# A change to a kernel

A Trainium2 kernel in raw Bass. Each change is traced through the code before it is run; then its result is given, and at the end why.

## The inputs

From the reference program:

~~~python
D_MODEL = 1024
BATCH = 1
SEQ = 256
DEPTH = 2
HEAD_DIM = 64
N_HEADS_A = 8
N_HEADS_B = 8
N_KV_B = 2
GQA_GROUP = N_HEADS_B // N_KV_B
DILATED_BRANCHES = ((128, 1), (512, 4), (2048, 16))
SWA_WINDOW = 128
BLK = 128
ROPE_THETA = 10000.0
D_FF = 3584
N_EXPERTS = 8
TOP_K = 2
RMS_EPS = 1e-5
WIDTH_A = N_HEADS_A * HEAD_DIM
WIDTH_B = N_HEADS_B * HEAD_DIM
KV_WIDTH_B = N_KV_B * HEAD_DIM
MIX_WIDTH = WIDTH_A + WIDTH_B
IN_SIZES = (WIDTH_A, WIDTH_A, WIDTH_A, WIDTH_B, KV_WIDTH_B, KV_WIDTH_B)
IN_WIDTH = sum(IN_SIZES)
IN_SPLITS = tuple(int(c) for c in np.cumsum(IN_SIZES)[:-1])
N_DENSE = (DEPTH + 1) // 2
N_MOE = DEPTH // 2
DEPTH_2 = 1
CTX_LEN = 256
GRID_W = 64
N_HEADS = 8
D_ATTN = N_HEADS * 2 * HEAD_DIM
D_HYENA = D_MODEL
SHORT_CONV = 3
FILTER_EMB = 33
FILTER_ORDER = 64
DECAY_TARGET = 1e-2
FAST_DECAY_PCT = 0.3
SLOW_DECAY_PCT = 1.5
D_FF_2 = 2816
Q_BLOCK = 128
N_MOD = 9
N_PROJ = 3 * D_HYENA + 3 * D_ATTN + 2 * D_MODEL
EPS = 1e-6
_drawn_inputs = setup_inputs
def setup_inputs(seed=0):
    out = dict(first_inputs(seed))
    for name, value in second_inputs(seed + 1).items():
        if name != "x":
            out[name + "_2"] = value
    return out
def setup_inputs(seed=0):
    import zlib
    import numpy as np
    out = dict(_drawn_inputs(seed))
    spreads = {}
    factors = {'mix_norm_a': 3.757,
     'mix_norm_b': 3.913,
     'sinks': 4.783,
     'ffn_norm': 3.191,
     'final_norm': 2.795,
     'b_ada_2': 3.733,
     'norm_g_2': 4.8,
     'hy_conv_b_2': 36.881,
     'filt_b1_2': 4.479,
     'filt_b2_2': 4.377,
     'filt_b3_2': 3.135,
     'filt_freq_2': 8.0,
     'lambda_k1_2': 24.632,
     'subln_g_2': 64.0,
     'lambda_q2_2': 3.835,
     'lambda_k2_2': 6.613}
    for name, (base, spread) in spreads.items():
        noise = np.random.default_rng([zlib.crc32(name.encode()), seed]).standard_normal(out[name].shape)
        drawn = base * np.exp(spread * noise) if base else spread * noise
        out[name] = jnp.asarray(drawn.astype(out[name].dtype))
    for name, factor in factors.items():
        out[name] = (out[name] * factor).astype(out[name].dtype)
    return out
~~~

## The kernel

This version passes the check below. Parts that the changes do not touch are left out, as marked.

~~~python
import math
from contextlib import ExitStack
import numpy as np
import concourse.bass as bass
from concourse import mybir
F32 = mybir.dt.float32
F32R = mybir.dt.float32r
I32 = mybir.dt.int32
U32 = mybir.dt.uint32
ALU = mybir.AluOpType
ACT = mybir.ActivationFunctionType
X = mybir.AxisListType.X
P = 128
SEQ = 256
D = 1024
KC = D // P
TILES = SEQ // P
# ... lines 18 to 23 left out
BW = 512
FB = 256
NB1 = FF // FB
NB2 = FF2 // FB
NADA = 9 * D // BW
# ... lines 29 to 36 left out
def shape_constants():
    L = SEQ
    parts = {}
    parts["ident"] = np.eye(P)
# ... lines 41 to 71 left out
    tt = t[:, None]
# ... lines 73 to 109 left out
def build(nc, t, out, AT1, N1, AT2, N2):
    ctx = ExitStack()
    with ctx:
# ... lines 113 to 118 left out
        hT = sb("hT", [P, KC, SEQ])
        hcT = sb("hcT", [P, KC, SEQ])
        xn = sb("xn", [P, TILES, D])
        ringA = sb("ringA", [P, 2, KC, BW])
        ringB = sb("ringB", [P, 2, FB // P, D])
# ... lines 124 to 128 left out
        modT = sb("modT", [P, 6, KC, 2])
        adaS = sb("adaS", [P, 3, 2, KC])
        cT = sb("cT", [P, KC, 32])
        arow = sb("arow", [P, 2, BW])
        sinkr = sb("sinkr", [P, 2, 8])
        rout = sb("rout", [P, KC, NE])
        sg = sb("sg", [P, 2, FB])
        hh = sb("hh", [P, 2, FB])
# ... lines 137 to 149 left out
        with nc.sbuf_tensor("arena", [P, AR_N], F32) as arena:
            pass
        with nc.sbuf_tensor("xs", [P, 2, KC, SEQ], F32R) as xs:
            pass
        SHARED = 2 * KC * P + TILES * P * 3 + TILES * NE
        sb("below", [P, SHARED])
        xgs = sb("xgs", [P, 2, KC, P], F32R)
        As = sb("As", [P, 2, 2, KC // 2, BW], F32R)
        Bs = sb("Bs", [P, FB // P, 2, D], F32R)
        hds = sb("hds", [P, 2, 2, FB // P, P], F32R)
# ... lines 160 to 173 left out
        S = [ar(11776, 4, 384), ar(16896, 4, 384)]
        PT = ar(13312, 4, 384)
        O = ar(14848, TILES, D)
        xgT = ar(0, KC, P)
# ... lines 178 to 189 left out
        x0T, uT = ar(H0, KC, SEQ), ar(H0 + 2048, KC, SEQ)
# ... lines 191 to 195 left out
        qT2 = ar(6144 + 256, KC, SEQ)
        kT2 = ar(8192 + 256, KC, 2 * SEQ)
# ... lines 198 to 204 left out
        def kv_dst(tt, n, cols):
            return kraw[:, tt, n * BW:n * BW + cols] if n < 2 else V2[:, tt, (n - 2) * BW:(n - 2) * BW + cols]
# ... lines 207 to 209 left out
        ps = ctx.enter_context(nc.psum_tensor("ps", [P, 8, 512], F32))
# ... lines 211 to 216 left out
        ident = k1("ident")
# ... lines 218 to 223 left out
        tile_done = sem("tile_done")
# ... lines 225 to 229 left out
        nrm_std, nrm_xn, nt_tp, nt_act, nt_dve = (sem(n) for n in ("nrm_std", "nrm_xn", "nt_tp", "nt_act", "nt_dve"))
        pj_act, pj_dve = sem("pj_act"), sem("pj_dve")
        silu_done, h_ready, tp_done, hdT_ready, down_done, acc_free = (sem(n) for n in ("silu_done", "h_ready", "tp_done", "hdT_ready", "down_done", "acc_free"))
        A_high, A_split = sem("A_high"), sem("A_split")
        B_high, B_low = sem("B_high"), sem("B_low")
        hd_high = sem("hd_high")
# ... lines 236 to 253 left out
        A_LANDED, TILES_THROUGH, landed, through = [], [], [[0, 0], [0, 0]], 0
# ... lines 255 to 263 left out
        def proj(name, nb, tiles=2, by="both"):
# ... lines 265 to 267 left out
            ja += {"both": nb * tiles // 2, "act": nb * tiles, "dve": 0}[by]
            jd += {"both": nb * tiles // 2, "dve": nb * tiles, "act": 0}[by]
        def ffn(name, nb, times=1):
# ... lines 271 to 302 left out
        call = {n: i for i, n in enumerate(NORMS)}
        XR = {n: i + 1 for i, n in enumerate(["out0", "dense", "out1", "moe", "final", "ff0c", "ff0x", "mixer", "ff1"])}
        SQ = {n: i + 1 for i, n in enumerate(["attn0", "mix0", "ffn0", "attn1", "mix1", "ff0c", "ffn1", "final", "ff0x", "ff0c_out", "mixc",
                                              "ff0x_out", "mixx", "wo_out", "ff1", "ff1_out"])}
        COL_OF = {m: j for j, m in enumerate((0, 1, 3, 4, 6, 7))}
# ... lines 308 to 314 left out
        def pairs(eng, nb, first=0, straight=False):
            lo, hi = first // 2, nb // 2
            if straight:
                for n in range(2 * lo, 2 * hi):
                    yield n, n // 2, n % 2
            elif hi - lo > 1:
                with eng.Fori(lo, hi) as i:
                    for u in range(2):
                        yield i * 2 + u, i, u
            elif hi - lo == 1:
                for u in range(2):
                    yield 2 * lo + u, lo, u
            if nb % 2:
                yield nb - 1, nb // 2, 0
        def blocks(eng, nb, body, head=1):
            m = (nb - 1) // 2
            for i in range(head):
                body(i, 0, False)
                body(i, 1, False)
            with eng.Fori(head, m) as i:
                body(i, 0, False)
                body(i, 1, False)
            for n in range(2 * m, nb):
# ... lines 338 to 343 stand in the diff
            return not isinstance(v, int) or v > 0
        def emptied(p, i, u, tt):
            T = p["tiles"]
            if p["by"] == "both":
                return (pj_act, i * T + (T // 2 * u + tt // 2 + 1 + p["ja"])) if tt % 2 == 0 else (pj_dve, i * T + (T // 2 * u + tt // 2 + 1 + p["jd"]))
            if p["by"] == "act":
                return pj_act, i * (2 * T) + (T * u + tt + 1 + p["ja"])
            return pj_dve, i * (2 * T) + (T * u + tt + 1 + p["jd"])
        class Chain:
            def __init__(self, eng, sm):
                self.eng, self.sm, self.n = eng, sm, 0
            def done(self, ins):
                ins.then_inc(self.sm, 1)
                self.n += 1
                self.eng.wait_ge(self.sm, self.n)
        block = ctx.enter_context(nc.Block())
        @block.sync
        def _(sp):
            w2d = lambda ap: ap.rearrange("(k p) n -> p k n", p=P)
            def half_free(a, h):
                if a - 2 in SPLIT:
                    sp.wait_ge(A_split, 2 * SPLIT[a - 2] + h + 1)
                elif h == 0:
                    sp.wait_ge(A_lo_free, a - 1)
                else:
                    sp.wait_ge(tile_done, TILES_THROUGH[a - 2])
            def load_A(a, n, w, width=BW, first=0):
                v = w2d(w)
                for h in range(2):
# ... lines 373 to 375 left out
                    sp.dma_start(ringA[:, a % 2, sl, 0:width], v[:, sl, bass.ds(n * BW + first, width)]).then_inc(A_full[a % 2][h], 16)
# ... lines 377 to 379 left out
            def load_ffn(p, wg, wu, wd, e=0):
                nb = p["nb"]
                vd = wd.rearrange("(k p) n -> p k n", p=P)
                def A(n, i, u):
                    a0 = p["a"] + u
                    for h in range(2):
                        if isinstance(i, int) and i == 0 and a0 - 2 not in SPLIT:
                            half_free(a0, h)
                        else:
                            sp.wait_ge(A_split, e * (2 * nb) + i * 4 + (2 * (p["q"] + u) - 3 + h))
                        sl = slice(4 * h, 4 * h + 4)
                        sp.dma_start(ringA[:, a0 % 2, sl, 0:FB], w2d(wg)[:, sl, bass.ds(n * FB, FB)]).then_inc(A_full[a0 % 2][h], 16)
                        sp.dma_start(ringA[:, a0 % 2, sl, FB:BW], w2d(wu)[:, sl, bass.ds(n * FB, FB)]).then_inc(A_full[a0 % 2][h], 16)
# ... lines 393 to 417 left out
            def load_experts(p, wg, wu, wd):
                nb = p["nb"]
                def A(e, i, u):
                    n, a0 = i * 2 + u, p["a"] + u
                    g, up = wg(e), wu(e)
                    for h in range(2):
                        if isinstance(e, int) and isinstance(i, int) and i == 0:
                            half_free(a0, h)
                        else:
                            sp.wait_ge(A_split, e * (2 * nb) + i * 4 + (2 * (p["q"] + u) - 3 + h))
                        sl = slice(4 * h, 4 * h + 4)
                        sp.dma_start(ringA[:, a0 % 2, sl, 0:FB], w2d(g)[:, sl, bass.ds(n * FB, FB)]).then_inc(A_full[a0 % 2][h], 16)
                        sp.dma_start(ringA[:, a0 % 2, sl, FB:BW], w2d(up)[:, sl, bass.ds(n * FB, FB)]).then_inc(A_full[a0 % 2][h], 16)
# ... lines 431 to 463 left out
            for l in range(2):
                wi = t["w_in"][l * D:(l + 1) * D, :]
                p = ph[f"in{l}"]
                for n in range(5):
                    load_A(p["a"] + n, n, wi, FB if n == 4 else BW)
# ... lines 469 to 488 left out
            for n, nm in enumerate(("filt_b1_2", "filt_b2_2", "filt_b3_2", "filt_freq_2")):
# ... lines 490 to 494 left out
            sp.wait_ge(i_used, KC)
            for n, nm in enumerate(("lambda_q1_2", "lambda_k1_2", "lambda_q2_2", "lambda_k2_2")):
# ... lines 497 to 510 left out
        def _(pe):
            mm = nc.tensor.matmul
            tr = nc.tensor.transpose
            def norm(c):
                for k in range(KC):
# ... lines 516 to 520 left out
                    for tt in range(TILES):
                        last = tr(ps[:, 2 + k % 2, tt * P:(tt + 1) * P], xn[:, tt, k * P:(k + 1) * P], ident)
# ... lines 523 to 526 left out
            def project(p, lhs, bank=lambda u, tt: 4 + 2 * u + tt, last_cols=BW, between=None):
                nb, T = p["nb"], p["tiles"]
                if p["ja"]:
                    pe.wait_ge(pj_act, p["ja"])
                    pe.wait_ge(pj_dve, p["jd"])
                for n, i, u in pairs(pe, nb, straight=not p["ja"]):
                    a0 = p["a"] + u
                    cols = last_cols if nb % 2 and isinstance(n, int) and n == nb - 1 else BW
                    for tt in range(T):
                        if not (isinstance(n, int) and n < 2):
                            pe.wait_ge(*emptied(p, i - 1, u, tt))
                        for k in range(KC):
                            if tt == 0 and k % 4 == 0:
                                pe.wait_ge(A_full[a0 % 2][k // 4], i * 16 + A_LANDED[a0])
                            m = mm(ps[:, bank(u, tt), 0:cols], lhs(tt, k), ringA[:, a0 % 2, k, 0:cols], start=k == 0, stop=k == KC - 1)
                            if tt == T - 1 and k == 3:
                                m.then_inc(A_lo_free, 1)
                        m.then_inc(tile_done, 1)
                    if between and n == 0:
                        between()
            def feed(p, lhs, T, e=0, ready=None, xsm=None, after=None, head=1, leads=True, drains=True):
# ... lines 548 to 587 stand in the diff
                                for half in range(2):
                                    m = mm(ps[:, 4 + 2 * tt + half, :], hds[:, buf, l, q, :], Bs[:, q, r, half * 512:(half + 1) * 512],
                                           start=first and q == 0 and n == 0, stop=q == 1 and n == 2, skip_group_check=True)
                        m.then_inc(down_done, 2 // T)
                def body(i, u, last):
                    lead = leads and isinstance(i, int) and i == 0 and u == 0
                    prev = (i, 0) if u else (i - 1, 1)
                    gu(i, u, 0)
                    if not lead:
                        turn(*prev)
                    gu(i, u, 1)
                    if not lead:
                        down(*prev)
                    if after and isinstance(i, int):
                        after(2 * i + u)
                    if last and drains:
                        turn(i, u)
                        down(i, u)
                blocks(pe, nb, body, head)
            moe = ph["moe"]
            def gather(e):
                pe.wait_ge(sel_ready, e + 1)
                if not isinstance(e, int) or e >= 2:
                    pe.wait_ge(added, 2 * e - 2)
                for half in range(2):
                    for k in range(4):
                        for tt in range(TILES):
                            o = (4 * half + k) * P
                            last = mm(ps[:, 6 + half, k * P:(k + 1) * P], xn[:, tt, o:o + P], sel[:, tt, :], start=tt == 0, stop=tt == TILES - 1)
                    last.then_inc(gathered, 1)
            def scatter(e, tt):
                if tt == 0:
                    pe.wait_ge(selgT_ready, e + 1)
                    pe.wait_ge(acc_free, e + (moe["f"] + 1))
                    if not isinstance(e, int) or e < NE - 1:
                        pe.wait_ge(xg_ready, 2 * e + 4)
                if tt or isinstance(e, int) and e == NE - 1:
                    pe.wait_ge(added, 2 * e + tt)
                for half in range(2):
                    last = mm(ps[:, 6 + half, :], selgT[:, tt, :], ye[:, half * 512:(half + 1) * 512], start=True, stop=True)
                last.then_inc(mixed_back, 1)
            def expert(e):
                first, final = isinstance(e, int) and e == 0, isinstance(e, int) and e == NE - 1
                def after(n):
                    if n in (2, 3) and not first:
                        scatter(e - 1, n - 2)
                    if n == NB1 - 2:
                        pe.wait_ge(selg_ready, e + 1)
                        for tt in range(TILES):
                            last = tr(ps[:, 3, tt * P:(tt + 1) * P], selg[:, tt, :], ident)
# ... lines 638 to 641 left out
            def spread_row(n):
                m, half = n // 2, n % 2
                pe.wait_ge(row_copied, n + 1)
                if m in COL_OF:
# ... lines 646 to 648 left out
                    for k in range(4):
                        last = mm(ps[:, 1, 2 * k:2 * k + 2], arow[:, n % 2, k * P:(k + 1) * P], both_rows, start=True, stop=True)
                    last.then_inc(spread, 1)
                else:
                    for q, (g, who) in enumerate(GATE_OF[m]):
                        pe.wait_ge(spread_copied, units_before(n) + q)
                        mm(ps[:, 1, :], k1("pick")[:, who * P:(who + 1) * P], arow[:, n % 2, :], start=True, stop=True).then_inc(spread, 1)
            def modulation(l, j):
# ... lines 657 to 662 left out
                for k in range(KC):
# ... lines 664 to 666 left out
                    m = mm(ps[q:q + 32, 1, :], cT[:, k, :], ringA[:, a0 % 2, k, :], start=k < 4, stop=k >= 4)
                    if k == 3:
                        m.then_inc(A_lo_free, 1)
                m.then_inc(tile_done, 1)
            def heads(l):
# ... lines 672 to 676 left out
                def turn_heads(c):
# ... lines 678 to 681 left out
                    for tt in range(TILES):
                        last = tr(ps[:, qk_bank(c), tt * P:(tt + 1) * P], qr[:, tt, c * P:(c + 1) * P], ident)
                    last.then_inc(qt_tp, 1)
                def scores(g):
# ... lines 686 to 688 left out
                    for j in range(4):
                        cq, ck, o, _ = head(4 * g + j)
                        mm(ps[:, 4 + j, 0:P], qkT[o:o + HD, cq, 0:P], qkT[o:o + HD, ck, 0:P], start=True, stop=True)
                        last = mm(ps[:, 4 + j, P:384], qkT[o:o + HD, cq, P:SEQ], qkT[o:o + HD, ck, :], start=True, stop=True)
                    last.then_inc(sc_done, 1)
                def turn_weights(g):
                    gi = 4 * l + g
                    pe.wait_ge(e_ready, gi + 1)
                    for j in range(4):
                        if 4 * gi + j >= 2:
                            pe.wait_ge(pt_act if j % 2 == 0 else pt_dve, 2 * gi + j // 2)
                        for q in range(3):
                            last = tr(ps[:, 2 + j % 2, q * P:(q + 1) * P], S[g % 2][:, j, q * P:(q + 1) * P], ident)
                        last.then_inc(pt_done, 1)
                def values(g):
# ... lines 704 to 706 left out
                    for j in range(4):
                        v = head(4 * g + j)[3]
                        pe.wait_ge(pt_act if j % 2 == 0 else pt_dve, 2 * gi + j // 2 + 1)
                        mm(ps[:, 0, j * P:j * P + HD], PT[:, j, 0:P], qkv[:, 0, v:v + HD], start=True, stop=True)
                        mm(ps[:, 0, j * P + HD:j * P + P], PT[:, j, P:2 * P], qkv[:, 0, v:v + HD], start=True, stop=False)
                        last = mm(ps[:, 0, j * P + HD:j * P + P], PT[:, j, 2 * P:3 * P], qkv[:, 1, v:v + HD], start=False, stop=True)
# ... lines 713 to 744 left out
            split_stream = lambda l, tt, k: xs[:, l, k, tt * P:(tt + 1) * P]
# ... lines 746 to 748 left out
            for g in range(3):
                r = VROWS[g]
                last = tr(ps[:, 2, g * P:g * P + r], vst[0:r, g, :], ident[0:r, 0:r])
            last.then_inc(vt_done, 1)
            for l in range(2):
                norm(call[f"attn{l}"])
                norm_ready(call[f"attn{l}"])
                project(ph[f"in{l}"], stream, last_cols=FB)
# ... lines 757 to 765 left out
                if l == 0:
                    feed(ph["dense"], split_stream, 2, ready=1, xsm=xs_split)
            pe.wait_ge(rows_in, 16 * 3)
            for tt in range(TILES):
                for k in range(KC):
                    last = mm(ps[:, 0, tt * NE:(tt + 1) * NE], stream(tt, k), rout[:, k, :], start=k == 0, stop=k == KC - 1)
# ... lines 772 to 774 left out
            mm(ps[:, 0, c0:c0 + NE], before, chosen[:, 0, :], start=True, stop=True)
            mm(ps[:, 0, c0 + NE:c0 + 2 * NE], before, chosen[:, 1, :], start=True, stop=False)
            mm(ps[:, 0, c0 + NE:c0 + 2 * NE], ones, chosen[:, 0, :], start=False, stop=True)
            for tt in range(TILES):
                last = mm(ps[:, 0, c0 + 2 * NE:c0 + 3 * NE], ones, chosen[:, tt, :], start=tt == 0, stop=tt == TILES - 1)
# ... lines 780 to 793 left out
            feed(ph["ff0c"], split_stream, 2, ready=2 * ph["ff0c"]["xc"] + 1, xsm=xs_split)
            norm(call["ff0x"])
            feed(ph["ff0x"], split_stream, 2, ready=2 * ph["ff0x"]["xc"] + 1, xsm=xs_split)
# ... lines 797 to 802 left out
            for j in range(3):
# ... lines 804 to 807 left out
                mm(ps[0:64, 0, 0:SEQ], flt[0:kk, 64 * j:64 * j + 64], rhs, start=True, stop=True).then_inc(f_mm, 1)
            pe.wait_ge(f_sin, 3)
            for tt in range(TILES):
                if tt:
                    pe.wait_ge(f_h, tt)
                for q in range(4):
                    last = mm(ps[:, 4 + q, :], flt[0:64, 256 + tt * P:256 + (tt + 1) * P],
# ... lines 815 to 817 left out
            for c in range(KC):
                for tt in range(TILES):
                    last = mm(ps[:, 0, c:c + 1], ha[:, tt, c * P:(c + 1) * P], ones[:, 0:1], start=tt == 0, stop=tt == TILES - 1)
# ... lines 821 to 823 left out
            for q in range(10):
# ... lines 825 to 828 left out
                for tt in range(TILES):
                    last = mm(ps[:, 4 + q % 4, :], dft[:, tt, colof[fc]:colof[fc] + P], src[:, tt, half * 512:(half + 1) * 512],
# ... lines 831 to 835 left out
            for n, i, u in pairs(pe, 6, straight=True):
                a0 = p["a"] + u
                for j in range(4):
                    if not (isinstance(n, int) and n == 0):
                        pe.wait_ge(z_used, i * 8 + (4 * u + j - 3))
                    for k in range(KC):
                        if j == 0 and k % 4 == 0:
                            pe.wait_ge(A_full[a0 % 2][k // 4], i * 16 + A_LANDED[a0])
                        m = mm(ps[:, 4 + j, 0:SEQ], ringA[:, a0 % 2, k, j * P:(j + 1) * P], hT[:, k, :], start=k == 0, stop=k == KC - 1)
                        if j == 3 and k == 3:
                            m.then_inc(A_lo_free, 1)
                    m.then_inc(tile_done, 1)
            pe.wait_ge(z_used, 24)
            for tt in range(TILES):
                for half in range(2):
# ... lines 851 to 853 left out
                    for c in range(4):
                        last = tr(ps[:, 2 + q % 2, c * P:(c + 1) * P], uT[:, 4 * half + c, tt * P:(tt + 1) * P], ident)
                    last.then_inc(ut_tp, 1)
            pe.wait_ge(ut_copied, 4)
            for half in range(2):
                if half:
                    pe.wait_ge(y_ready, 1)
                for fc in range(4):
                    for tt in range(TILES):
                        last = mm(ps[:, 4 + fc, :], dft[:, tt, fc * P:(fc + 1) * P], utok[:, tt, half * 512:(half + 1) * 512],
# ... lines 864 to 866 left out
            for c in range(KC):
# ... lines 868 to 871 left out
                for fc in range(4):
                    last = mm(ps[:, c % 2, 0:SEQ], Y[:, fc, c * P:(c + 1) * P], idft[:, fc, :], start=fc == 0, stop=fc == 3)
                last.then_inc(i_mm, 1)
            pe.wait_ge(i_used, KC)
            project(ph["hyo"], lambda tt, k: uT[:, k, tt * P:(tt + 1) * P])
            project(ph["q2"], stream)
            project(ph["kv2"], both, bank=lambda u, tt: 4 * (1 - u) + tt)
            pe.wait_ge(pj_act, ph["gt2"]["ja"])
            pe.wait_ge(pj_dve, ph["gt2"]["jd"])
            for c in range(KC):
                for who in range(3):
# ... lines 883 to 886 left out
                    for tt in range(TILES):
                        src = qraw[:, tt, c * P:(c + 1) * P] if who == 0 else kraw[:, 2 * (who - 1) + tt, c * P:(c + 1) * P]
                        last = tr(ps[:, 2 + q % 2, tt * P:(tt + 1) * P], src, ident)
# ... lines 890 to 892 left out
            def scores(n):
# ... lines 894 to 896 left out
                for m in range(2):
                    last = mm(ps[:, 4 + 2 * (n % 2) + m, :], qT2[HD * m:HD * m + HD, h, tt * P:(tt + 1) * P], kT2[HD * m:HD * m + HD, h, :], start=True, stop=True)
                last.then_inc(s2_mm, 1)
            def gates_part(n):
                p, tile, half = ph["gt2"], n // 2, n % 2
                a0, tt, bank = p["a"] + tile // 2, tile % 2, 1 + 2 * (tile % 2)
                if half == 0 and tile >= 2:
                    pe.wait_ge(pj_act, p["ja"] + tile - 1)
                for k in range(4 * half, 4 * half + 4):
                    if tt == 0 and k % 4 == 0:
                        pe.wait_ge(A_full[a0 % 2][half], A_LANDED[a0])
                    m = mm(ps[:, bank, :], stream(tt, k), ringA[:, a0 % 2, k, :], start=k == 0, stop=k == KC - 1)
                if half:
                    m.then_inc(tile_done, 1)
# ... lines 911 to 914 left out
            for n in range(NU):
# ... lines 916 to 921 left out
                for q in range(4):
                    last = tr(ps[:, 2, q * P:(q + 1) * P], E2[:, n % 2, 0, q * P:(q + 1) * P], ident)
# ... lines 924 to 928 left out
                for q in range(4):
                    last = mm(ps[:, 0, 0:P], PT2[:, n % 2, q * P:(q + 1) * P], V2[:, q, h * P:(h + 1) * P], start=q == 0, stop=q == 3)
                last.then_inc(s2_pv, 1)
            for c in range(KC):
# ... lines 933 to 936 left out
                for tt in range(TILES):
                    last = tr(ps[:, 2 + q % 2, tt * P:(tt + 1) * P], O2[:, tt, c * P:(c + 1) * P], ident)
# ... lines 939 to 942 left out
            for c in range(KC):
# ... lines 944 to 947 left out
                for tt in range(TILES):
                    last = tr(ps[:, 2 + q % 2, tt * P:(tt + 1) * P], YH[:, tt, c * P:(c + 1) * P], ident)
# ... lines 950 to 954 left out
            feed(ph["ff1"], split_stream, 2, ready=2 * ph["ff1"]["xc"] + 1, xsm=xs_split)
        @block.gpsimd
        def _(pool):
# ... lines 958 to 961 left out
            for m, j in COL_OF.items():
                last = G.tensor_tensor(modT[:, j, :, :], modT[:, j, :, :], vcol[:, 2, 8 * m:8 * m + 8].unsqueeze(2).broadcast_to([P, KC, 2]), ALU.add)
# ... lines 964 to 970 left out
            for w, (gain, bias, rows_, fac) in enumerate(((1, 2, (0, 1), 0.5), (3, 5, (2,), 1.0), (5, 8, (3,), 0.5))):
# ... lines 972 to 983 left out
        def _(act):
# ... lines 985 to 1005 left out
            def chunks(c, scale, bias, dst, parts=False):
                for k in range(0, KC, 2):
                    act.wait_ge(nt_tp, 8 * c + k + 1)
                    kw = {} if bias is None else dict(bias=bias(k))
                    A(dst[:, k, :], ps[:, 2 + k % 2, 0:SEQ], ACT.Copy if bias is None else ACT.Identity, scale=scale(k), **kw).then_inc(nt_act, 1)
                    if parts and k % 4 == 2:
                        h = k // 4
                        act.wait_ge(nt_act, 4 * c + 2 * (h + 1))
                        act.wait_ge(nt_dve, 4 * c + 2 * (h + 1))
                        A(xs[:, 0, 4 * h:4 * h + 4, :], dst[:, 4 * h:4 * h + 4, :], ACT.Copy).then_inc(xs_high, 1)
            def copy_out(p, dst, func=ACT.Copy, last_cols=BW, bank=lambda u, tt: 4 + 2 * u + tt, straight=True):
                nb, T = p["nb"], p["tiles"]
                for n, i, u in pairs(act, nb, straight=straight):
                    cols = last_cols if nb % 2 and isinstance(n, int) and n == nb - 1 else BW
                    for tt in range(0, T, 2 if p["by"] == "both" else 1):
                        act.wait_ge(tile_done, i * (2 * T) + (u * T + tt + 1 + p["td"]))
                        A(dst(tt, n, cols), ps[:, bank(u, tt), 0:cols], func).then_inc(pj_act, 1)
            def A_parts(p, e, i, u, h):
                act.wait_ge(A_full[(p["a"] + u) % 2][h], e * (16 * p["nb"]) + i * 32 + A_LANDED[p["a"] + u])
                if h == 0:
                    act.wait_ge(A_lo_free, e * p["nb"] + i * 2 + (p["a"] + u))
                else:
                    act.wait_ge(tile_done, e * (2 * p["nb"]) + i * 4 + TILES_THROUGH[p["a"] + u - 1])
                A(As[:, h, 0, :, :], ringA[:, (p["a"] + u) % 2, 4 * h:4 * h + 4, :], ACT.Copy).then_inc(A_high, 1)
            def x_parts(src, c, high=xs_high):
                act.wait_ge(nt_act, 4 * (c + 1))
                act.wait_ge(nt_dve, 4 * (c + 1))
                for h in range(2):
                    A(xs[:, 0, 4 * h:4 * h + 4, :], src[:, 4 * h:4 * h + 4, :], ACT.Copy).then_inc(high, 1)
# ... lines 1035 to 1046 stand in the diff
                    if not (leads and isinstance(i, int) and i == 0 and u == 0):
                        hidden(*((i, 0) if u else (i - 1, 1)))
                    nxt = (i + 1, 0) if u else (i, 1)
                    if not last or ahead:
                        A_parts(p, e, *nxt, 0)
                    if last and split_rows:
                        split_rows(0)
                    for tt in range(T):
                        act.wait_ge(tile_done, thru(p, T, e, i, u, tt))
                        v = ffn_count(p, T, e, i, u, tt, 3 - T)
                        if started(v):
                            act.wait_ge(h_ready, v)
                        A(sg[:, tt if T == 2 else u, :], ps[:, tt if T == 2 else u, 0:FB], ACT.Silu).then_inc(silu_done, 2 // T)
                    if not last or ahead:
                        A_parts(p, e, *nxt, 1)
                    if last and split_rows:
                        split_rows(1)
                    b0 = p["b"] + u
                    act.wait_ge(B_full[b0 % 2], e * (8 * nb) + i * 16 + 16 * (b0 // 2 + 1))
                    v = ffn_count(p, 2, e, i, u, 1, 1)
                    if started(v):
                        act.wait_ge(down_done, v)
                    A(Bs[:, :, 0, :], ringB[:, b0 % 2, :, :], ACT.Copy).then_inc(B_high, 1)
                    if last and drains:
                        hidden(i, u)
                blocks(act, nb, body, head)
            def spread_row(n):
                m, half = n // 2, n % 2
                for q in range(UNITS[n]):
                    act.wait_ge(spread, units_before(n) + q + 1)
                    if m in COL_OF:
                        A(modT[:, COL_OF[m], 4 * half:4 * half + 4, :], ps[:, 1, 0:8].rearrange("p (k w) -> p k w", w=2), ACT.Copy).then_inc(spread_copied, 1)
                    else:
                        A(gateG[:, GATE_OF[m][q][0], half * BW:(half + 1) * BW], ps[:, 1, :], ACT.Copy).then_inc(spread_copied, 1)
            def modulation(l, j):
                n = NADA // 2 * l + j
                act.wait_ge(tile_done, ph[f"ada{l}"]["td"] + j + 1)
                if n >= 2:
                    act.wait_ge(spread, units_before(n - 1))
                A(arow[:, n % 2, :], ps[:, 1, :], ACT.Copy).then_inc(row_copied, 1)
            def rows_part(e, h):
                act.wait_ge(xg_ready, 2 * e + (h + 1))
                A(xgs[:, 0, 4 * h:4 * h + 4, :], xgT[:, 4 * h:4 * h + 4, :], ACT.Copy).then_inc(xg_high, 1)
            def keep_y(e):
                act.wait_ge(down_done, e * (2 * NB1) + (ph["moe"]["s"] + 2 * NB1))
                A(ye[:, :], ps[:, 4:6, :].rearrange("p a b -> p (a b)"), ACT.Copy).then_inc(acc_free, 1)
            def expert(e):
                first, final = isinstance(e, int) and e == 0, isinstance(e, int) and e == NE - 1
                def before(n):
                    if n == 1 and not first:
                        keep_y(e - 1)
                    if n == NB1 - 1:
                        act.wait_ge(selg_tp, e + 1)
                        A(selgT[:, :, :].rearrange("p a b -> p (a b)"), ps[:, 3, 0:TILES * P], ACT.Copy).then_inc(selgT_ready, 1)
# ... lines 1101 to 1105 left out
            A(cT[:, :, 0:2].rearrange("p k w -> p w k"), vcol[:, 0, 96:112].rearrange("p (w k) -> p w k", w=2), ACT.Silu).then_inc(c_silu, 1)
# ... lines 1107 to 1115 left out
            for l in range(2):
                norm(call[f"attn{l}"], [(x_in, 32)] if l == 0 else [(x_ready, XR["dense"])], lambda tt: x[:, tt, :], col(8 * l), dst=hT)
                copy_out(ph[f"in{l}"], lambda tt, n, cols: qkv[:, tt, n * BW:n * BW + cols], last_cols=FB)
                def heads_out(c):
                    act.wait_ge(qt_tp, 14 * l + c + 1)
                    A(qkT[:, c, :], ps[:, qk_bank(c), 0:SEQ], ACT.Copy).then_inc(qt_act, 1)
# ... lines 1122 to 1145 left out
                for g in range(4):
                    spread_row(row + 2 * g + 1)
                    for j in (0, 2):
                        act.wait_ge(pt_done, 4 * (4 * l + g) + j + 1)
                        A(PT[:, j, :], ps[:, 2, 0:384], ACT.Copy).then_inc(pt_act, 1)
# ... lines 1151 to 1172 left out
            nc.scalar.preload_act_table(ACT.Silu)
# ... lines 1174 to 1189 left out
            def acc_squares(nm, c):
                act.wait_ge(nt_tp, 8 * (call[c] + 1))
                act.wait_ge(down_done, ph[nm]["s"] + 2 * NB2)
# ... lines 1193 to 1208 left out
            for q in range(0, 10, 2):
# ... lines 1210 to 1212 left out
                A(KF[:, q // 2, 0:512], ps[:, 4 + q % 4, :], ACT.Copy).then_inc(k_copied, 1)
            for q in range(4):
                act.wait_ge(ut_tp, q + 1)
                A(utok[:, q // 2, (q % 2) * 512:(q % 2 + 1) * 512], ps[:, 2 + q % 2, :], ACT.Copy).then_inc(ut_copied, 1)
            act.wait_ge(i_used, KC)
            copy_out(ph["hyo"], lambda tt, n, cols: YH[:, tt, n * BW:(n + 1) * BW])
            copy_out(ph["q2"], lambda tt, n, cols: qraw[:, tt, n * BW:(n + 1) * BW])
            copy_out(ph["kv2"], kv_dst, bank=lambda u, tt: 4 * (1 - u) + tt)
            for q in range(0, 24, 2):
                act.wait_ge(qt_tp, 28 + q + 1)
                A(qk_dst(q), ps[:, 2, 0:SEQ], ACT.Copy).then_inc(qt_act, 1)
# ... lines 1224 to 1234 left out
            for n in range(16):
# ... lines 1236 to 1238 left out
                A(PT2[:, n % 2, :], ps[:, 2, :], ACT.Copy).then_inc(s2_pt, 1)
                if n < 15:
                    weigh(n + 1)
                if n % 2:
                    tile, p = n // 2, ph["gt2"]
                    act.wait_ge(tile_done, p["td"] + tile + 1)
                    b, tt = tile // 2, tile % 2
                    A((SGh if b < 2 else SGd)[:, tt, (b % 2) * BW:(b % 2 + 1) * BW], ps[:, 1 + 2 * tt, :], ACT.Copy).then_inc(pj_act, 1)
            act.wait_ge(sl_sq, 1)
            A(small[:, 432:448], small[:, 416:432], ACT.Sqrt, scale=1.0 / P, bias=epsc[1e-6]).then_inc(sl_std, 1)
            for q in range(24, 32, 2):
                act.wait_ge(qt_tp, 28 + q + 1)
                A(hcT[:, q - 24, :], ps[:, 2, 0:SEQ], ACT.Copy).then_inc(qt_act, 1)
# ... lines 1252 to 1255 left out
            for q in range(32, 40, 2):
                act.wait_ge(qt_tp, 28 + q + 1)
                A(hcT[:, q - 32, :], ps[:, 2, 0:SEQ], ACT.Copy).then_inc(qt_act, 1)
            copy_out(ph["wo"], lambda tt, n, cols: YH[:, tt, n * BW:(n + 1) * BW])
# ... lines 1260 to 1268 left out
        def _(dve):
# ... lines 1270 to 1286 left out
            def chunks(c, scale, dst, bias=None, parts=None):
                for k in range(1, KC, 2):
# ... lines 1289 to 1295 left out
            def x_low(src, done, h, high, split):
                dve.wait_ge(high, 2 * done + h + 1)
                V.tensor_tensor(xs[:, 1, 4 * h:4 * h + 4, :], src[:, 4 * h:4 * h + 4, :], f32(xs[:, 0, 4 * h:4 * h + 4, :]), ALU.subtract).then_inc(split, 1)
            def copy_out(p, dst, last_cols=BW, bank=lambda u, tt: 4 + 2 * u + tt):
                nb, T = p["nb"], p["tiles"]
                for n, i, u in pairs(dve, nb, straight=True):
                    cols = last_cols if nb % 2 and n == nb - 1 else BW
                    for tt in range(1, T, 2):
                        dve.wait_ge(tile_done, n * T + tt + 1 + p["td"])
                        V.tensor_copy(dst(tt, n, cols), ps[:, bank(u, tt), 0:cols]).then_inc(pj_dve, 1)
            def add_out(p, between):
                for n in range(p["nb"]):
                    for tt in range(TILES):
                        dve.wait_ge(tile_done, 2 * n + tt + 1 + p["td"])
                        x_ = x[:, tt, n * BW:(n + 1) * BW]
                        V.tensor_tensor(x_, x_, ps[:, 4 + 2 * (n % 2) + tt, :], ALU.add).then_inc(pj_dve, 1)
                    if n == 0 and between:
                        dve.wait_ge(mods_ready, 1)
                        between()
                dve.wait_ge(pj_dve, p["jd"] + 2 * p["nb"])
                dve.sem_inc(x_ready, 1)
            def reduce_angle(src, dst, k):
                ch.done(V.tensor_scalar(k, src, 1.0 / (2 * math.pi), MAGIC, ALU.mult, ALU.add))
                ch.done(V.tensor_scalar(k, k, MAGIC, None, ALU.subtract))
                ch.done(V.scalar_tensor_tensor(dst, k, -C1, src, ALU.mult, ALU.add))
                ch.done(V.scalar_tensor_tensor(dst, k, -C2, dst, ALU.mult, ALU.add))
                ch.done(V.scalar_tensor_tensor(dst, k, -C3, dst, ALU.mult, ALU.add))
                ch.done(V.tensor_scalar(dst, dst, PI_IN, -PI_IN, ALU.min, ALU.max))
            def A_parts(p, e, i, u, h):
                dve.wait_ge(A_high, e * (2 * p["nb"]) + i * 4 + (2 * (p["q"] + u) + h + 1))
                V.tensor_tensor(As[:, h, 1, :, :], ringA[:, (p["a"] + u) % 2, 4 * h:4 * h + 4, :], f32(As[:, h, 0, :, :]), ALU.subtract).then_inc(A_split, 1)
            def x_parts(src, done, high=xs_high, split=xs_split):
                for h in range(2):
                    x_low(src, done, h, high, split)
# ... lines 1330 to 1340 stand in the diff
                    nxt = (i + 1, 0) if u else (i, 1)
                    if not last or ahead:
                        A_parts(p, e, *nxt, 0)
                    if last and split_rows:
                        split_rows(0)
# ... lines 1346 to 1355 stand in the diff
                        split_rows(1)
                    dve.wait_ge(B_high, e * nb + i * 2 + (p["b"] + u + 1))
                    V.tensor_tensor(Bs[:, :, 1, :], ringB[:, (p["b"] + u) % 2, :, :], f32(Bs[:, :, 0, :]), ALU.subtract).then_inc(B_low, 1)
                    if after and isinstance(i, int):
                        after(2 * i + u)
                    if last and drains:
                        hidden(i, u)
                blocks(dve, nb, body, head)
                if drains:
                    dve.wait_ge(down_done, e * (2 * nb) + (p["s"] + 2 * nb))
            def acc(tt):
                return ps[:, 4 + 2 * tt:6 + 2 * tt, :].rearrange("p a b -> p (a b)")
            def one_hot(e, n, gated):
                flat = lambda v: v[:, bass.ds(e, 1), :].rearrange("p o t -> p (o t)")
                pcol, gcol = (small[:, 346:348], small[:, 348:350]) if gated else (small[:, 350:352], small[:, 352:354])
                V.tensor_copy(pcol, flat(slots))
                V.tensor_copy(gcol, flat(gates)).then_inc(col_ready, 1)
                dve.wait_ge(col_ready, n)
                for tt in range(TILES):
                    if gated:
                        last = V.tensor_scalar(selg[:, tt, :], k1("iota"), pcol[:, tt:tt + 1], gcol[:, tt:tt + 1], ALU.is_equal, ALU.mult)
# ... lines 1377 to 1388 left out
            def rows_part(e, h):
                dve.wait_ge(xg_high, 2 * e + (h + 1))
                V.tensor_tensor(xgs[:, 1, 4 * h:4 * h + 4, :], xgT[:, 4 * h:4 * h + 4, :], f32(xgs[:, 0, 4 * h:4 * h + 4, :]), ALU.subtract).then_inc(xg_split, 1)
            def expert(e):
                first, final = isinstance(e, int) and e == 0, isinstance(e, int) and e == NE - 1
# ... lines 1394 to 1453 left out
            for l in range(2):
# ... lines 1455 to 1459 left out
                for n in range(5):
                    cols = FB if n == 4 else BW
                    dve.wait_ge(tile_done, p["td"] + 2 * n + 2)
                    V.tensor_copy(qkv[:, 1, n * BW:n * BW + cols], ps[:, 5 + 2 * (n % 2), 0:cols]).then_inc(pj_dve, 1)
# ... lines 1464 to 1481 left out
                def maxima(g):
# ... lines 1483 to 1489 left out
                    if g >= 2:
                        sk = sinkr[:, l, 4 * (g - 2):4 * (g - 2) + 4].unsqueeze(2).broadcast_to([P, 4, 2])
                        ch.done(V.tensor_tensor(nm2(168 + o), nm2(168 + o), sk, ALU.max))
                        ch.done(V.tensor_tensor(nm2(136 + o), sk, nm2(168 + o), ALU.subtract))
# ... lines 1494 to 1551 left out
            V.tensor_tensor(small[:, 304:306], top[:, :, 1], top[:, :, 0], ALU.subtract).then_inc(rt_exp, 1)
# ... lines 1553 to 1567 left out
            ch.done(V.tensor_scalar(slots[:, :, :], slots[:, :, :], 1.0, None, ALU.subtract))
# ... lines 1569 to 1627 left out
            for tt in range(TILES):
# ... lines 1629 to 1636 left out
                ch.done(V.tensor_tensor(hd[:, tt, :], hs[:, tt, :], hd[:, tt, :], ALU.subtract))
# ... lines 1638 to 1640 left out
            ch.done(V.tensor_scalar(rn, ps[:, 0, 0:KC], 1e-6, None, ALU.add))
# ... lines 1642 to 1646 left out
            for c in range(24):
                bk = ps[:, 4 + c % 4, :]
                dst = x0T[:, c, :] if c < 8 else uT[:, c - 8, :] if c < 16 else xn[:, 0, 0:SEQ]
                dve.wait_ge(tile_done, ph["z"]["td"] + c + 1)
# ... lines 1651 to 1658 left out
            for half in range(2):
# ... lines 1660 to 1662 left out
                for fc in range(2):
# ... lines 1664 to 1668 left out
                    V.tensor_tensor(Y[:, fc, cs_], Y[:, fc, cs_], t1, ALU.subtract)
# ... lines 1670 to 1674 left out
            for c in range(KC):
# ... lines 1676 to 1681 left out
            copy_out(ph["hyo"], lambda tt, n, cols: YH[:, tt, n * BW:(n + 1) * BW])
            copy_out(ph["q2"], lambda tt, n, cols: qraw[:, tt, n * BW:(n + 1) * BW])
# ... lines 1684 to 1689 left out
            copy_out(ph["kv2"], kv_dst, bank=lambda u, tt: 4 * (1 - u) + tt)
# ... lines 1691 to 1704 left out
            ch.done(V.tensor_tensor(lam, small[:, 388:389], small[:, 389:390], ALU.subtract))
# ... lines 1706 to 1716 left out
            for n in range(16):
# ... lines 1718 to 1724 left out
                V.scalar_tensor_tensor(e0, e0, ri[:, 0:1], e1, ALU.mult, ALU.subtract).then_inc(s2_p, 1)
# ... lines 1726 to 1744 left out
            for n in range(2):
                for tt in range(TILES):
                    c = slice(n * BW, (n + 1) * BW)
                    dve.wait_ge(tile_done, p["td"] + 2 * n + tt + 1)
# ... lines 1749 to 1754 left out
            copy_out(ph["wo"], lambda tt, n, cols: YH[:, tt, n * BW:(n + 1) * BW])
# ... lines 1756 to 1783 left out
~~~

## The check

Each version is built for the chip and then run in the instruction-level simulator with its race detector on. The run must end, and the outputs must be finite and agree with the reference within bounds. A version can fail by a data race, a semaphore race, a deadlock, NaN or inf, wrong values, a read of memory that it has not written, or a refusal by the build. The simulator fills memory that was never written with NaN and refuses most reads of bytes that still belong to an earlier tile.

## Change 1, to the kernel above

~~~diff
--- before.py
+++ after.py
@@ -338,6 +338,8 @@
                 body(m, n % 2, n == nb - 1)
         def ffn_count(p, T, e, i, u, tt, back=0):
             return e * (2 * p["nb"]) + i * 4 + (2 * u + (tt + 1) * (2 // T) - 2 * back + p["s"])
+        def turned(p, e, i, u, back=0):
+            return e * p["nb"] + i * 2 + (u + 1 - back)
         def thru(p, T, e, i, u, tt, back=0):
             return ffn_count(p, T, e, i, u, tt, back) + (p["td"] - p["s"])
         def started(v):
@@ -548,40 +550,48 @@
                 nb = p["nb"]
                 def gu(i, u, h):
                     a_ = e * (2 * nb) + i * 4 + (2 * (p["q"] + u) + h + 1)
-                    for tt in range(T):
-                        bank = tt if T == 2 else u
-                        if h == 0:
-                            v = ffn_count(p, T, e, i, u, tt, 3 - T)
-                            if started(v):
-                                pe.wait_ge(h_ready, v)
-                        if tt == 0:
-                            pe.wait_ge(A_split, a_)
-                            if isinstance(i, int) and i == 0 and u == 0:
-                                pe.wait_ge(xsm, ready + h)
+                    if h == 0:
+                        v = ffn_count(p, T, e, i, u, T - 1, 3 - T)
+                        if started(v):
+                            pe.wait_ge(h_ready, v)
+                    pe.wait_ge(A_split, a_)
+                    if isinstance(i, int) and i == 0 and u == 0:
+                        pe.wait_ge(xsm, ready + h)
+                    if T == 2:
+                        for q in range(2):
+                            for o in (q, 2 + q):
+                                for k in range(4 * h, 4 * h + 4):
+                                    for n, (l, r) in enumerate(((0, 0), (1, 0), (0, 1))):
+                                        m = mm(ps[:, o, 0:SEQ], As[:, h, r, k % 4, o * P:(o + 1) * P], xs[:, l, k, :],
+                                               start=k == 0 and n == 0, stop=k == KC - 1 and n == 2)
+                            if h == 1:
+                                m.then_inc(tile_done, 1)
+                    else:
                         for k in range(4 * h, 4 * h + 4):
                             for n, (l, r) in enumerate(((0, 0), (0, 1), (1, 0))):
-                                m = mm(ps[:, bank, :], lhs(l, tt, k), As[:, h, r, k % 4, :], start=k == 0 and n == 0, stop=k == KC - 1 and n == 2)
+                                m = mm(ps[:, u, :], lhs(l, 0, k), As[:, h, r, k % 4, :], start=k == 0 and n == 0, stop=k == KC - 1 and n == 2)
                         if h == 1:
-                            m.then_inc(tile_done, 2 // T)
+                            m.then_inc(tile_done, 2)
                     if h == 0:
                         m.then_inc(A_lo_free, 1)
                 def turn(i, u):
-                    for tt in range(T):
-                        pe.wait_ge(h_ready, ffn_count(p, T, e, i, u, tt))
-                        v = ffn_count(p, T, e, i, u, tt, 1)
-                        if started(v):
-                            pe.wait_ge(hdT_ready, v)
-                        for q in range(2):
-                            m = tr(ps[:, 2 + tt, q * P:(q + 1) * P], hh[:, tt if T == 2 else u, q * P:(q + 1) * P], ident)
-                        m.then_inc(tp_done, 2 // T)
+                    if T == 2:
+                        return
+                    pe.wait_ge(h_ready, ffn_count(p, T, e, i, u, 0))
+                    v = ffn_count(p, T, e, i, u, 0, 1)
+                    if started(v):
+                        pe.wait_ge(hdT_ready, v)
+                    for q in range(2):
+                        m = tr(ps[:, 2, q * P:(q + 1) * P], hh[:, u, q * P:(q + 1) * P], ident)
+                    m.then_inc(tp_done, 1)
                 def down(i, u):
                     first = isinstance(i, int) and i == 0 and u == 0
                     for tt in range(T):
                         buf = tt if T == 2 else u
                         if first and tt == 0 and (p["f"] or not isinstance(e, int)):
                             pe.wait_ge(acc_free, e + p["f"])
-                        pe.wait_ge(hdT_ready, ffn_count(p, T, e, i, u, tt))
                         if tt == 0:
+                            pe.wait_ge(hdT_ready, ffn_count(p, T, e, i, u, T - 1))
                             pe.wait_ge(B_low, e * nb + i * 2 + (p["b"] + u + 1))
                         for q in range(2):
                             for n, (l, r) in enumerate(((0, 0), (0, 1), (1, 0))):
@@ -1035,12 +1045,16 @@
             def feed(p, T, e=0, ahead=False, head=1, leads=True, drains=True, before=None, split_rows=None):
                 nb = p["nb"]
                 def hidden(i, u):
-                    for tt in range(T):
-                        act.wait_ge(tp_done, ffn_count(p, T, e, i, u, tt))
-                        v = ffn_count(p, T, e, i, u, tt, 1)
-                        if started(v):
-                            act.wait_ge(down_done, v)
-                        A(hds[:, tt if T == 2 else u, 0, :, :].rearrange("p a b -> p (a b)"), ps[:, 2 + tt, 0:FB], ACT.Copy).then_inc(hd_high, 2 // T)
+                    v = ffn_count(p, T, e, i, u, T - 1, 1)
+                    if started(v):
+                        act.wait_ge(down_done, v)
+                    if T == 1:
+                        act.wait_ge(tp_done, turned(p, e, i, u))
+                        A(hds[:, u, 0, :, :].rearrange("p a b -> p (a b)"), ps[:, 2, 0:FB], ACT.Copy).then_inc(hd_high, 2)
+                    else:
+                        for q in range(2):
+                            act.wait_ge(h_ready, ffn_count(p, T, e, i, u, q))
+                            A(hds[:, :, 0, q, :], hh[:, q, :].rearrange("p (t s) -> p t s", t=TILES), ACT.Copy).then_inc(hd_high, 1)
                 def body(i, u, last):
                     if before and isinstance(i, int):
                         before(2 * i + u)
@@ -1330,11 +1344,13 @@
             def feed(p, T, e=0, ahead=False, head=1, leads=True, drains=True, after=None, split_rows=None):
                 nb = p["nb"]
                 def hidden(i, u):
-                    for tt in range(T):
-                        buf = tt if T == 2 else u
-                        dve.wait_ge(hd_high, ffn_count(p, T, e, i, u, tt))
-                        flat = lambda v: v.rearrange("p a b -> p (a b)")
-                        V.tensor_tensor(flat(hds[:, buf, 1, :, :]), ps[:, 2 + tt, 0:FB], f32(flat(hds[:, buf, 0, :, :])), ALU.subtract).then_inc(hdT_ready, 2 // T)
+                    for q in range(T):
+                        dve.wait_ge(hd_high, ffn_count(p, T, e, i, u, q))
+                        if T == 1:
+                            flat = lambda v: v.rearrange("p a b -> p (a b)")
+                            V.tensor_tensor(flat(hds[:, u, 1, :, :]), ps[:, 2, 0:FB], f32(flat(hds[:, u, 0, :, :])), ALU.subtract).then_inc(hdT_ready, 2)
+                        else:
+                            V.tensor_tensor(hds[:, :, 1, q, :], hh[:, q, :].rearrange("p (t s) -> p t s", t=TILES), f32(hds[:, :, 0, q, :]), ALU.subtract).then_inc(hdT_ready, 1)
                 def body(i, u, last):
                     if not (leads and isinstance(i, int) and i == 0 and u == 0):
                         hidden(*((i, 0) if u else (i - 1, 1)))
@@ -1346,10 +1362,16 @@
                     for tt in range(T):
                         buf = tt if T == 2 else u
                         dve.wait_ge(silu_done, ffn_count(p, T, e, i, u, tt))
-                        v = ffn_count(p, T, e, i, u, tt, 3 - T)
-                        if started(v):
-                            dve.wait_ge(tp_done, v)
-                        V.tensor_tensor(hh[:, buf, :], sg[:, buf, :], ps[:, buf, FB:BW], ALU.mult).then_inc(h_ready, 2 // T)
+                        if T == 1:
+                            v = turned(p, e, i, u, 2)
+                            if started(v):
+                                dve.wait_ge(tp_done, v)
+                            V.tensor_tensor(hh[:, u, :], sg[:, u, :], ps[:, u, FB:BW], ALU.mult).then_inc(h_ready, 2)
+                        else:
+                            v = ffn_count(p, T, e, i, u, tt, 1)
+                            if started(v):
+                                dve.wait_ge(hdT_ready, v)
+                            V.tensor_tensor(hh[:, tt, :], sg[:, tt, :], ps[:, 2 + tt, 0:SEQ], ALU.mult).then_inc(h_ready, 1)
                     if not last or ahead:
                         A_parts(p, e, *nxt, 1)
                     if last and split_rows:
~~~

### Trace

1. Hunks in order.
 - `turned`: a new count, one per block, with no base.
 - PE `feed`: for T == 2, `gu` writes [feature, token] results to `ps[:, o, 0:SEQ]`, o = 0..3, from `As` slices and `xs`. `turn` returns at once. `tp_done` rises by 1, for T == 1 only. `down` takes one `hdT_ready` wait.
 - ACT `hidden`: T == 2 copies `hh` into `hds`; T == 1 still reads bank 2.
 - DVE `hidden`: T == 2 subtracts from `hh`.
 - DVE body: T == 2 multiplies `sg[:, tt]` by bank 2 + tt; the guards on `hh` change.

2. Layout. `load_ffn` puts `wg` in columns 0:256 and `wu` in 256:512 of the ring, so `As[..., o*P:(o+1)*P]` is gate half 0, gate half 1, up half 0, up half 1 for o = 0..3. With `As` [128, 128] stationary and `xs[:, l, k, :]` [128, 256] moving, bank o gets 128 features by 256 tokens. The terms (0,0), (1,0), (0,1) are high·high, low·high and high·low in (xs, As), the old three. `start` falls on k = 0, n = 0 and `stop` on k = 7, n = 2. Each group has its own bank, so no `start` clears another open group. 256 fp32 columns fit a bank.

3. SiLU reads `ps[:, tt, 0:FB]`, and FB = SEQ = 256. `tile_done` rises after o = 2+q at h = 1, so count 1 means that banks 0 and 2 are done, count 2 banks 1 and 3. `thru` for tt = 0, 1 gives exactly these. PE works on banks 1 and 3 while ACT reads 0 and DVE reads 2: distinct banks.

4. `hh[:, q, :]` holds 128 features by 256 tokens. `rearrange("p (t s) -> p t s", t=TILES)` gives [128, 2, 128], and `hds[:, :, 0, q, :]` is [128, 2, 128]. `down` reads `hds[:, buf, l, q, :]` as [feature, token] for token tile buf, with `Bs[:, q, ...]` on the same features. That is the old layout without a transpose. All operands are SBUF on ACT and DVE; partitions come from dim 0. The multiply has one PSUM input (`ps[:, 2 + tt]`) and one SBUF input (`sg`), within the limit of one PSUM tensor for VectorE.

5. Counts for T == 2, base s, block 0: `h_ready` s+1, s+2; ACT waits s+q+1, then `hd_high` s+1, s+2; DVE then raises `hdT_ready` to s+1, s+2; `down` waits s+2. Block 1 (i=0, u=1): `gu` waits `h_ready` for `ffn_count(..., 1, 1)` = 2+2-2+s = s+2, so the DVE reads of banks 2 and 3 and the SiLU reads before them are over. A middle block (i=2, u=0) waits s+8, four finished blocks. The last, n = 10 (i=5, u=0), waits s+20. No shortfall.

6. Can `hh` be overwritten early? The multiply waits `hdT_ready` at `ffn_count(..., tt, 1)`, s+tt+1 in block 1. ACT's copy came before it through `hd_high`, and DVE's `hidden` for the previous block stands first in the body. `hds` is guarded by `down_done` with tt = 1, back = 1: in `hidden(0,1)` that is s+2, block 0's full `down`. Both sides advance, since PE's `down(n-1)` follows `gu(n,1)` and neither waits on block n's hidden part. No cycle.

7. T == 1. One `tp_done` per turn; `turned` for e=0, i=0, u=0 is 1, for e=1 is nb+1, which agrees as the experts are the only T == 1 feed named in the printed code. The multiply's back = 2 matches the two-deep `hh[:, u]`: block 2 waits 1. `hd_high`, `hdT_ready` and `h_ready` still rise by 2. The `turn` guard on bank 2 through `hdT_ready` is kept. Any `tp_done` wait in lines left out cannot be checked.

8. Banks 2 and 3 are newly written by `gu`. Who else holds them when a feed starts? The norm: `tr(ps[:, 2 + k % 2, ...])`, read by ACT for even k and by DVE for odd k. PE runs `norm(call["ff0x"])` and then `feed(ph["ff0x"], ...)` on adjoining lines; no `norm_ready` stands between. The left-out waits at 516-520 come before the transposes inside the k loop; the four lines after the transpose must hold the `nt_tp` increment and `norm_ready`, so a closing wait inside `norm` hardly fits. After it, the reads of k = 6 (bank 2, ACT) and k = 7 (bank 3, DVE) may still be open.

9. Which wait of `gu(0,0,0)` could cover those reads? `h_ready` at s concerns the previous feed. `xsm` at `ready + h` with h = 0 asks only for the first half of `xs`. In ACT's `chunks` with `parts`, that half is copied at k = 2 after `nt_act` and `nt_dve` reach 4c+2, before the k = 4 and k = 6 reads on ACT's FIFO. The `xs_split` for it can therefore precede the reads of k = 6 and 7. The wait for `ready + 1` comes only with h = 1, after `gu` has already written banks 2 and 3 for k = 0..3.

10. The remaining candidate is `A_split`. If block 0's `A_parts` were issued on ACT and DVE after the norm chunks, FIFO order would cover the reads. Those leading calls, and which norms pass `parts`, are left out. The `x_parts` route would also cover them, as it waits for `nt_act` and `nt_dve` at 4(c+1) before either half. Yet the split into `parts` serves only to let the first half of `gu` start before the norm ends, which requires `A_split` earlier; and `ahead` can make block 0's split inside the preceding feed. On that arrangement `mm(ps[:, 2, 0:SEQ])` and ACT's read of `ps[:, 2, 0:SEQ]` have no order. Formerly `gu` touched banks 0 and 1 only, so the half wait was enough. The PSUM page says that the hardware neither arbitrates nor stalls such a pair in one bank and quadrant.

11. The end of a feed: the next norm transposes into bank 2 after PE's last `down`, which waited `hdT_ready`, itself after the DVE reads of banks 2 and 3. This side is ordered. In the expert loop, T == 1 keeps banks 2 and 3 as before.

12. Weighing. Arithmetic, layout and counts hold through the feed. The weak place is the entry of a T == 2 feed, where `gu` writes banks 2 and 3 under a wait for half the norm's output while the k = 6 and k = 7 reads may be open. The deciding placement of the first `A_parts` is not printed, so a pass remains possible. A data race on PSUM banks 2 and 3 is the forecast.

Verdict before the run: it fails with a data race (chance of passing: 36 in 100).

### Result

The version failed with a data race.

~~~text
PsumBankConflict: PSUM bank conflict (core 0): PE WRITE(ps) and the earlier Activation READ(ps) both use PSUM bank 2, partitions 0-31, and nothing orders them: the earlier instruction is Activation instruction #108 and engine PE is only synchronized with Activation instructions through #107.
Prior Instruction I-9470 : ACT Activation wait:S[nt_tp]>=23 out=[dt.float32@hT_set+1536:[[2048, 128], [1, 256]]] in=[dt.float32@ps_set+1024:[[4096, 128], [1, 256]], 0, dt.float32@vcol_set+22:[[384, 128], [1, 1]], 0] func=ActivationFunctionType.Copy  update:S[nt_act]++1
Current Instruction I-1644 :  PE Matmult out=[dt.float32@ps_set+1024:[[4096, 128], [1, 256]]] in=[dt.float32r@xs_set:[[4096, 128], [1, 256]], dt.float32r@As_set+256:[[8192, 128], [1, 128]]] start_tensor_calc=True stop_tensor_calc=False tile_size=(128, 128) tile_position=(0, 0) 
~~~

## Trying a fix

Steps 8 to 10 found it: `nt_tp` 23 is `8 * c + k + 1` with c = 2, k = 6, and `As_set+256` is o = 2. Before o = 2, PE needs `ready + 1`, whose `xs_high` follows ACT's waits for `nt_act` and `nt_dve` at 4c+4; o = 0 can keep `ready`.

~~~diff
--- before.py
+++ after.py
@@ -561,4 +561,6 @@
                         for q in range(2):
                             for o in (q, 2 + q):
+                                if h == 0 and o == 2 and isinstance(i, int) and i == 0 and u == 0:
+                                    pe.wait_ge(xsm, ready + 1)
                                 for k in range(4 * h, 4 * h + 4):
                                     for n, (l, r) in enumerate(((0, 0), (1, 0), (0, 1))):
~~~

The second half of `xs` is split only after ACT and DVE have read the last transposes, so banks 2 and 3 are both free before o = 2, and o = 3 follows in order. The wait already stood at h = 1, so its count is known. A deadlock would need that half to depend on `gu(0, 0, 0)`, which no printed line shows. Left-out `tp_done` waits and later feeds, not reached by this run, are the remaining risk. Chance of passing: 80 in 100.

The patched version passed the check.

The run confirms that the wait for `ready + 1` before o = 2 orders bank 2, and the check found no second fault behind the first; the patched version was not run on a chip. The wait stands at the entry of every T == 2 feed that is printed; the message shows the fault at one of them, c = 2. The patch gives up an overlap: in `gu(0, 0, 0)` o = 0 alone still runs under `ready`, and o = 1 now waits behind o = 2 although bank 1 was not at fault. The run did not test the T == 1 counts alone.

## Why change 1 failed

A wait for part of a producer's output covers only the reads that come before that part. The rule for the banks is the PSUM page's: two engines on one bank and quadrant need an order between them, and the hardware does not arbitrate.

In the passing kernel `gu` wrote banks 0 and 1, and `turn`, which wrote banks 2 and 3, ran after the h = 1 wait. A chip is exposed to a collision or overwritten data.

The trace in hindsight. Steps 8 to 10 decided it. Recounted: block 1 waits s+2, i=2 u=0 waits s+8, n=10 waits s+20; the last holds for the eleven-block NB2 feeds, while NB1 feeds were not walked to their end.

Steps 8 and 10 rested on left-out lines: a closing wait in `norm`, and the place of the first `A_parts`. The message settles both for c = 2: neither ordered the k = 6 read. The DVE read of k = 7 in bank 3 is likely the same fault, unnamed; the wait in the patched version covers it as well. The patched version keeps the layout and counts of steps 2 to 7.

To carry over. When a phase starts on a wait for part of an earlier phase's output and a change gives it new PSUM banks, check which accesses to those banks that partial wait covers; later accesses of the earlier phase may still be open.
